# A change to a kernel

A Trainium2 kernel in raw Bass. Each change is traced through the code before it is run; then its result is given, and at the end why.

## The inputs

From the reference program:

~~~python
D_MODEL = 1024
BATCH = 1
SEQ = 256
DEPTH = 4
CTX_LEN = 256
GRID_W = 64
N_MIXERS = 3
WIDTH = D_MODEL
POOL_WINDOWS = (2, 4, 8, 16)
N_POOL_GROUPS = 4
POOL_GROUP = WIDTH // N_POOL_GROUPS
HEAD_DIM = 64
N_HEADS = WIDTH // HEAD_DIM
WIN_ROWS_MAX = 8
WIN_COLS = 16
CONV_WIDTH = 3
EPS = 1e-6
N_POOL_LAYERS = (DEPTH + 2) // 3
N_NA_LAYERS = (DEPTH + 1) // 3
N_CONV_LAYERS = DEPTH // 3
DEPTH_2 = 2
CHUNK = 64
D_HEAD = 64
QBLOCK = 128
ROPE_THETA = 10000.0
A_HEADS = 4
A_DV = 2 * D_HEAD
B_HEADS = 8
B_LOOKBACK = 8
B_BAND = (B_LOOKBACK + 1) * CHUNK
B_MAX_REL = 256
B_REL_SIZE = CHUNK + B_MAX_REL
C_HEADS = 4
C_DV = 2 * D_HEAD
N_BRANCH = 3
D_FF = 2816
A_QK = A_HEADS * 2 * D_HEAD
A_V = A_HEADS * A_DV
B_QKV = B_HEADS * D_HEAD
C_QK = C_HEADS * D_HEAD
C_V = C_HEADS * C_DV
SPLITS = (A_QK, A_QK, A_V, B_QKV, B_QKV, B_QKV, C_QK, C_QK, C_V, C_V, N_BRANCH * D_MODEL)
IN_COLS = sum(SPLITS)
_drawn_inputs = setup_inputs
def setup_inputs(seed=0):
    out = dict(first_inputs(seed))
    for name, value in second_inputs(seed + 1).items():
        if name != "x":
            out[name + "_2"] = value
    return out
def setup_inputs(seed=0):
    import zlib
    import numpy as np
    out = dict(_drawn_inputs(seed))
    spreads = {}
    factors = {'norm_g': 2.746,
     'na_rpb': 8.0,
     'conv_db': 8.0,
     'ffn1_norm_2': 3.905,
     'a_q_norm_2': 7.157,
     'a_k_norm_2': 6.998,
     'a_lambda_k1_2': 3.426,
     'a_subln_2': 13.165,
     'b_q_norm_2': 8.0,
     'b_k_norm_2': 8.0,
     'c_out_norm_2': 6.845,
     'ffn2_norm_2': 3.981,
     'b_rel_bias_2': 3.465}
    for name, (base, spread) in spreads.items():
        noise = np.random.default_rng([zlib.crc32(name.encode()), seed]).standard_normal(out[name].shape)
        drawn = base * np.exp(spread * noise) if base else spread * noise
        out[name] = __import__('jax').numpy.asarray(drawn.astype(out[name].dtype))
    for name, factor in factors.items():
        out[name] = (out[name] * factor).astype(out[name].dtype)
    return out
~~~

## The kernel

This version passes the check below. Parts that the changes do not touch are left out, as marked.

~~~python
from contextlib import ExitStack
import concourse.bass as bass
from concourse import mybir
F32 = mybir.dt.float32
F32R = mybir.dt.float32r
ALU = mybir.AluOpType
ACT = mybir.ActivationFunctionType
AX = mybir.AxisListType
P = 128
D = 1024
SEQ = 256
NT = SEQ // P
KC = D // P
EPS = 1e-6
DEPTH = 4
HD = 64
GRID_W = 64
NA_HEADS = 16
RPB_C = 31
RPB_HEAD = 15 * RPB_C
LAYERS = 2
FF = 2816
FF_PAIRS, FF_REST = 5, 256
# ... lines 24 to 30 left out
ADA_COLS = 6
ADA_FIRST = 4
ADA_PAIRED = 10
ADA_ORDER = (0, 2, 1, 3) + tuple(range(4, DEPTH * ADA_COLS))
ADA_AT = {"p0_in": {5: 4, 7: 5, 9: 6, 11: 7, 13: 8, 15: 9},
          "na_in": {5: 10, 7: 11, 9: 12, 11: 13, 13: 14, 15: 15, 17: 16, 19: 17},
          "cv_in": {5: 18, 9: 19, 13: 20, 26: 21}, "p3_in": {5: 22, 11: 23}}
ADA_SUMMED = (5, 7, 9) + tuple(range(10, DEPTH * ADA_COLS))
# ... lines 39 to 42 left out
C_COND, C_FFN1, C_MIX, C_FFN2, C_PSCALE, C_DW, C_DB, C_ADAB, C_NORMG = 0, 16, 32, 48, 64, 80, 104, 112, 208
NCOL = 240
AQ, AK, AV, BQ, BK, BV, CQ, CK, CV, CG, GATES = 0, 512, 1024, 1536, 2048, 2560, 3072, 3328, 3584, 4096, 4608
NA_COLS, NA_CTX, CTX_RES = 4096, 8192, 12288
POOL_COLS = 2048
# ... lines 48 to 50 left out
NA_ROW = 7680
# ... lines 52 to 64 left out
MIX_TURNS = ((AK, 4), (AK + 256, 6), (AQ, 0), (AQ + 256, 2), (BK, 12), (BK + 256, 14), (BQ, 8), (BQ + 256, 10), (CK, 18), (CQ, 16))
MIX_TURN_AT = {11: (0, 1), 13: (2, 3), 17: (4, 5), 19: (6, 7), 31: (8, 9)}
MIX_UNITS, MIX_SOFT, MIX_FIRST = 10, 8, 16
MIX_Y = {1: (41, 4, 8, 12), 0: (45, 6, 0, 4), 2: (49, 4, 16, 20)}
MERGED_BANK = (0, 1, 4, 5)
# ... lines 70 to 77 stand in the diff
G0, B0, GN = {}, {}, {}
_g = _b = 0
for _name, _ng, _nb in PLAN:
    G0[_name], B0[_name], GN[_name] = _g, _b, _ng
# ... lines 82 to 85 left out
def ada_of(stage, n):
    return {g - 4 * n: a for g, a in ADA_AT.get(stage, {}).items() if g // 4 == n}
# ... lines 88 to 90 left out
    def one(self, what):
        self.n += 1
        self.marks[self.name, what] = self.n
        return 1
    def count(self, what):
        return self.marks.get((self.name, what), 1)
def on(base, step, i):
    return base if i is None else i * step + base
def free(ap, dims, at=0):
    return bass.AP(ap.tensor, ap.offset + at, [list(ap.ap[0])] + [list(d) for d in dims])
def program(nc, I, out, marks):
    na_rows = nc.dram_tensor("na_rows", (GRID_W, NA_ROW), F32, kind="Internal").ap()
    rel_rows = nc.dram_tensor("rel_rows", (LAYERS, P, REL_PITCH), F32, kind="Internal").ap()
    with ExitStack() as ctx:
        def sb(name, shape, dt=F32):
            return ctx.enter_context(nc.sbuf_tensor(name, shape, dt))
        def sem(name):
            return ctx.enter_context(nc.semaphore(name))
# ... lines 109 to 121 stand in the diff
        na_mask = sb("na_mask", [P, SEQ])
        cols = sb("cols", [P, NCOL])
        mods = sb("mods", [P, DEPTH * 24, 2])
# ... lines 125 to 129 left out
        mix_cols = sb("mix_cols", [P, 8])
        lam = sb("lam", [P, 8])
        stat = sb("stat", [P, 64])
# ... lines 133 to 142 stand in the diff
        ada_in = [[sem(f"ada_in{u}{k}") for k in range(4)] for u in range(2)]
        ada_used, ada_turned, ada_read = sem("ada_used"), sem("ada_turned"), sem("ada_read")
# ... lines 145 to 147 left out
        group_used = sem("group_used")
        acc_free = [sem("acc_free0"), sem("acc_free1")]
        param_in, x_in, ctx_in, const_in = sem("param_in"), sem("x_in"), sem("ctx_in"), sem("const_in")
        bias_in = [sem("bias_in0"), sem("bias_in1")]
        scratch_in, rel_in = sem("scratch_in"), sem("rel_in")
        bias_masked = sem("bias_masked")
        table_in = sem("table_in")
# ... lines 155 to 157 left out
        pe_done, act_done, dve_done = sem("pe_done"), sem("act_done"), sem("dve_done")
        pe_s, act_s, dve_s, part_s = (Signal(x, n, marks) for x, n in ((pe_done, "pe"), (act_done, "act"), (dve_done, "dve"), (ada_part, "part")))
        def reads(b, i=None):
            return on(b // 2 + 2, 1, i)
# ... lines 162 to 169 left out
        def ada_sum(a, c, dims, at=0):
            return free(qt[:, 0:1, 0:1], dims, 16 * SEQ + 2 * P + (c if conditions(a) > 1 else a % 2) * 512 + at)
        def ada_bank(b, n, tiles):
            return bank_of_tile(b - 1, 3 - n if tiles > NT else 3)
        def bank_of_tile(b, t):
            return 2 * (b % 2) + t % 2 + 4 * (t // 2)
        def qk_lo_at(chunk):
            base, width = ((0, NA_COLS), (D, NA_COLS), (NA_CTX, 2048))[chunk // 8]
            return base + (chunk % 2) * width + (chunk % 8) // 2 * SEQ, width
        def qk_lo(chunk, rows, at, n):
            o, _ = qk_lo_at(chunk)
            return proj_r[rows, o + at:o + at + n]
        def qk_lo_pair(k):
            o, width = qk_lo_at(2 * k)
# ... lines 184 to 186 left out
        def na_rows_of(u, dims, at=0):
            where, o = ((full, 0), (full, 1024), (proj, CTX_RES))[u % 3]
# ... lines 189 to 202 left out
            return (1, 0, 1)[j // 4]
        def hidden_ready(engine, name, l, j):
# ... lines 205 to 211 stand in the diff
            else:
                engine.wait_ge(pe_done, pe_s.count(("sum", stage, t, nb)))
        def x_made(engine, stage, t, nb):
            if t == 1:
                engine.wait_ge(acc_free[(B0[stage] + nb) % 2], reads(B0[stage] + nb))
            else:
                engine.wait_ge(dve_done, dve_s.count(("x", stage, t, nb)))
# ... lines 219 to 226 left out
        def end_of(stage):
            return G0[stage] + GN[stage] - 1
        def pj(col, n, width, t=None, at=0, p0=0, p1=P):
            base = proj[p0:p1, 0:1]
            if t is None:
                return free(base, [[width, NT], [1, n]], at + col)
            return free(base, [[1, n]], at + t * width + col)
        block = ctx.enter_context(nc.Block())
        @block.sync
        def _(sp):
# ... lines 237 to 245 left out
            def ada_weights(a):
                v = I["ada_w"][ADA_ORDER[a] // ADA_COLS].rearrange("(c p) n -> p c n", p=P)
                for k in range(4):
                    before = a - 2 if a <= ADA_PAIRED else a - 1
# ... lines 250 to 408 left out
        def _(act):
            parts = [0]
            def split(n, i=None):
                for _ in range(n):
                    s = parts[0]
                    g = s
                    if g >= GROUPS:
                        return
                    act.wait_ge(raw_in[g % SLOTS], on(16 * (g // SLOTS + 1), 16, i))
                    act.activation(w_hi[:, g % SLOTS, :], raw[:, g % SLOTS, :],
                                   ACT.Copy).then_inc(hi_done, 1)
                    parts[0] += 1
            def load(dst, src, s):
                act.dma_start(dst, src).then_inc(s, 16)
# ... lines 423 to 442 left out
            def rms_halves(key, prev, t):
# ... lines 444 to 449 left out
                act.activation(rstat[:, t:t + 1], stat[:, 2 * t + 1:2 * t + 2], ACT.Sqrt, bias=stat[:, 8 + t:9 + t],
                               scale=1.0 / D).then_inc(act_done, act_s.one(("rms", key, t)))
# ... lines 452 to 506 left out
            def after_half(key, prev, k, gain):
# ... lines 508 to 510 left out
                rows_normed(key, 0)
                split(1)
# ... lines 513 to 525 stand in the diff
                    o = s * 1024 + nb * 512
# ... lines 527 to 533 stand in the diff
                        load(free(qt[:, 0:1, 0:1], [[1, D]]), bass.AP(I["final_g"].tensor, 0, [[0, P], [1, D]]), final_gain_in)
# ... lines 535 to 574 stand in the diff
                               ACT.Copy, scale=0.125 if k < 4 else 1.0).then_inc(act_done, act_s.one(("qk_hi", "na", k)))
            def na_z_high(k):
                act.wait_ge(dve_done, dve_s.count(("na_z", k)))
                act.wait_ge(group_used, end_of("na_in") + 1)
                act.activation(xt_hi[0][:, 2 * k:2 * k + 2, :], ps[:, NA_Z_BANK[k], :].rearrange("p (c n) -> p c n", c=2),
                               ACT.Copy).then_inc(act_done, act_s.one(("xhi", "naz", 0, k)))
            def na_gate(n):
                g = G0["na_in"] + 4 * n
                act.wait_ge(group_used, g + 4)
                act.activation(pj(3 * D + (n - 6) * 512, 512, NA_COLS), ps[:, 0:2, :], ACT.Tanh,
                               scale=0.5).then_inc(act_done, act_s.one(("na_tanh", n)))
# ... lines 586 to 708 left out
                def pair_of(n):
                    return ps[:, 2 * ((b + n) % 2):2 * ((b + n) % 2) + 2, :]
# ... lines 711 to 887 left out
        def _(pe):
            held, turned = {}, set()
            def read_out(bank):
                if bank in held:
                    reader, what = held.pop(bank)
                    pe.wait_ge(reader.sem, reader.count(what))
            def mm3(o, t, chunk, hi, lo, start, stop, s=None):
                s, at = t // 2 if s is None else s, slice((t % 2) * P, (t % 2 + 1) * P)
                h, c = xt_hi[s][:, chunk, at], xt_lo[s][:, chunk, at]
                pe.matmul(o, h, hi, start=start, stop=False)
                pe.matmul(o, h, lo, start=False, stop=False)
                return pe.matmul(o, c, hi, start=False, stop=stop)
            def bank_of(b, t):
                return 2 * (b % 2) + t % 2 + 4 * (t // 2)
            def weights(g, i=None):
                pe.wait_ge(lo_done, on(g + 1, 8, i))
                return g % SLOTS
            def ada_products(a, bank):
                for k in range(4):
                    pe.wait_ge(ada_in[ada_place(a)][k], ada_loads(a))
                    for c in range(2):
                        m = 2 * k + c
                        for j in range(4):
                            last = pe.matmul(ps[32 * j:32 * j + 32, bank, 0:P], cond[:, m, :],
                                             free(ada_slot(k, a), [[P, 4], [1, 32]], c * 512 + 32 * j), start=m == 0, stop=m == KC - 1)
                    last.then_inc(ada_used, 1)
            def ada_total(a, bank):
                n = conditions(a)
                pe.wait_ge(ada_used, 4 * a + 4)
                for j in range(4):
                    for c in range(n):
                        last = pe.matmul(ps[32 * j:32 * j + 32, bank, 0:P], pick[:, 1 - c:33 - c], ada_sum(a, c, [[P, 4], [1, 32]], 32 * j),
                                         start=c == 0, stop=c == n - 1)
                last.then_inc(ada_totalled, 1)
# ... lines 922 to 1034 left out
            def blocks(stage, n, nw, key, tiles=(0, 1)):
                g, b = G0[stage], B0[stage]
                ada = [ada_of(stage, j) for j in range(n)]
# ... lines 1038 to 1055 left out
            def last_chunks(stage, key, k0, k1, tiles, place, then, buf=None):
                g, b = G0[stage], B0[stage]
                turn_at = k0 + (1 if stage[0] in "fm" else 2)
                for t in tiles:
                    for nb in range(2):
                        for k in range(k0, k1):
# ... lines 1062 to 1066 left out
                                    x_made(pe, stage, 3, 1)
                                turn_tile(then, 0)
# ... lines 1069 to 1076 stand in the diff
                                last.then_inc(group_used, 1)
                        if t != tiles[-1] or nb == 0:
                            last.then_inc(pe_done, pe_s.one(("sum", stage, t, nb)))
            def turn(key, s, k, src, reader, first=0, bank=None):
                if bank is None:
                    bank = 4 + (k + first) % 4
                read_out(bank)
                for c in range(2):
                    for t in range(NT):
                        last = pe.transpose(ps[:, bank, c * SEQ + t * P:c * SEQ + (t + 1) * P], src(t, c), ident[:])
                last.then_inc(pe_done, pe_s.one(("tp", key, s, k)))
                held[bank] = reader
            def gates(key, l, s=0):
                for nb in range(2):
                    bank = gate_bank(key, s, nb)
                    read_out(bank)
                    for c in range(4):
                        col = mods[:, 24 * l + 16 + nb * 4 + c, s:s + 1]
                        last = pe.transpose(ps[:, bank, c * P:(c + 1) * P], free(col, [[0, P]]), ident[:])
                    last.then_inc(pe_done, pe_s.one(("gate", key, s, nb)))
# ... lines 1097 to 1115 stand in the diff
                                lo, hi = ((0, P + POOL_REACH), (P - POOL_REACH, SEQ))[t]
                                last = pe.matmul(ps[:, bank, c * SEQ + lo:c * SEQ + hi],
                                                 pj((2 * k + c) * P, P, POOL_COLS, t=t, at=s * 2 * POOL_COLS),
                                                 free(bias[:, 0:1], [[1, hi - lo]], k * 512 + t * SEQ + lo), start=t == 0, stop=t == 1,
# ... lines 1120 to 1158 stand in the diff
                                       w_lo[:, s, nb * 512:(nb + 1) * 512], k == 0, False)
                    if some[-1] == tiles[-1]:
# ... lines 1161 to 1172 stand in the diff
                    for k in range(4):
                        out_group(k, (2, 3))
                last_chunks(name + "_out", name + "z", 4, 8, (2, 3, 0, 1)[-2 * streams:], lambda k: k, "na" if streams > 1 else "f10")
# ... lines 1176 to 1396 left out
                        pe.wait_ge(reader.sem, reader.count(("qt", l, k)))
# ... lines 1398 to 1529 left out
        def _(dve):
# ... lines 1531 to 1537 left out
            dve.wait_ge(pe_done, pe_s.count("cols"))
            dve.tensor_copy(cols[:], ps[:, 4, 0:NCOL]).then_inc(dve_done, dve_s.one("cols"))
            dve.wait_ge(dve_done, dve_s.count("cols"))
            dve.wait_ge(act_done, act_s.count("cond"))
            def ada_block(a, bank):
                n, to = conditions(a), 4 * ADA_ORDER[a]
                if a in ADA_SUMMED:
                    dve.wait_ge(ada_totalled, ADA_SUMMED.index(a) + 1)
                else:
                    dve.wait_ge(ada_used, 4 * a + 4)
                if a > 1:
                    dve.wait_ge(ada_read, a - 1)
                dve.transpose(ps[:, bank, P:2 * P], ps[:, bank, 0:P]).then_inc(ada_turned, 1)
# ... lines 1551 to 1557 stand in the diff
                for c in range(n):
                    for m in range(KC):
                        k, half = m // 2, m % 2
                        w, scale = ada_slot(k, a)[:, half * 512:(half + 1) * 512], cond[:, m, c:c + 1]
                        if half == 0 and c == 0:
                            dve.wait_ge(ada_in[ada_place(a)][k], ada_loads(a))
                        if c + m:
                            before = (c, m - 1) if m else (c - 1, KC - 1)
                            if before[1] % 2 and before[0] == n - 1:
                                dve.wait_ge(ada_used, 4 * a + (before[1] + 1) // 2)
                            else:
                                dve.wait_ge(ada_part, part_s.count((a, *before)))
                        if m == 0:
                            last = dve.tensor_scalar(acc, w, scale, None, ALU.mult)
                        else:
                            to = acc if m < KC - 1 else ada_sum(a, c, [[1, 512]])
                            last = dve.scalar_tensor_tensor(out=to, in0=w, scalar=scale, in1=acc, op0=ALU.mult, op1=ALU.add)
                        if half and c == n - 1:
# ... lines 1576 to 1588 stand in the diff
            def ada_beside(stage, n, tiles):
                ada_sums(stage, n, tiles)
                ada_turns(stage, n, tiles)
# ... lines 1592 to 1596 left out
            def layer_gains(l):
                dve.wait_ge(ada_read, ADA_COLS * l + 4)
                for c in range(2 if l < 2 else 1):
                    dve.scalar_tensor_tensor(
                        out=gains[:, l, c, :], in0=mods[:, 24 * l + 8:24 * l + 16, c], scalar=1.0,
                        in1=cols[:, C_NORMG + 8 * l:C_NORMG + 8 * l + 8], op0=ALU.add, op1=ALU.mult).then_inc(dve_done, dve_s.one(("gains", l, c)))
                dve.wait_ge(dve_done, dve_s.count(("gains", l, 1 if l < 2 else 0)))
            def first_gains(half):
                dve.wait_ge(ada_read, 2 * half + 2)
# ... lines 1606 to 1625 left out
            def scaled_tile(key, t, scale, shift, half=None):
                n = KC // units_of(t)
                some = range(units_of(t)) if half is None else units_of_half(t, half)
# ... lines 1629 to 1637 left out
            def full_units(key, t, units, scale, shift):
                n = KC // units_of(t)
                for u in units:
                    dve.wait_ge(pe_done, pe_s.count(("tp", key, t, u)))
# ... lines 1642 to 1644 left out
                    last.then_inc(dve_done, dve_s.one(("full", key, t, u)))
            def low_of_tile(key, t, u, n):
                dve.wait_ge(act_done, act_s.count(("xhi", key, t, u)))
                at = (slice(None), slice(u * n, (u + 1) * n), slice((t % 2) * P, (t % 2 + 1) * P))
                dve.tensor_tensor(xt_lo[t // 2][at], ps[:, turn_bank(key, t, u), 0:n * P].rearrange("p (c n) -> p c n", c=n),
                                  xt_hi[t // 2][at].bitcast(F32), ALU.subtract).then_inc(dve_done, dve_s.one(("xt", key, t, u)))
            def low_of_normed(key, t, gain, unit=None):
                for u in range(4) if unit is None else (unit,):
                    dve.wait_ge(act_done, act_s.count(("xhi", key, t, u)))
                    for f in (2 * u, 2 * u + 1):
                        last = dve.scalar_tensor_tensor(
                            out=xt_lo[0][:, f, t * P:(t + 1) * P], in0=ps[:, turn_bank(key, t, u), (f % 2) * P:(f % 2 + 1) * P],
                            scalar=cols[:, gain + f:gain + f + 1], in1=xt_hi[0][:, f, t * P:(t + 1) * P].bitcast(F32),
                            op0=ALU.mult, op1=ALU.subtract)
# ... lines 1659 to 1669 stand in the diff
                                         scalar=scale, in1=qk_hi[:, 2 * k:2 * k + 2, :].bitcast(F32), op0=ALU.mult,
                                         op1=ALU.subtract).then_inc(dve_done, dve_s.one(("qk_lo", key, k)))
            def pair_of(b, s=0):
                k = 4 * s + 2 * (b % 2)
                return ps[:, k:k + 2, :]
            def bank_of(b, t):
                return 2 * (b % 2) + t % 2 + 4 * (t // 2)
            def gated_sum(stage, key, t, nb):
# ... lines 1678 to 1686 left out
                if t == 1:
                    last.then_inc(acc_free[(B0[stage] + nb) % 2], 1)
# ... lines 1689 to 1721 left out
            def after_half(key, prev, factor, gain):
# ... lines 1723 to 1730 left out
                x_made(dve, prev, 1, 1)
                normed(key, 1)
# ... lines 1733 to 1766 stand in the diff
                    ada_beside("na_in", n, 4)
                    if n == 5:
                        for k in NA_EARLY:
                            low_of_qk("na", k, 0.125 if k < 4 else 1.0)
                    dve.wait_ge(group_used, g + 4 * n + 3 + 1)
# ... lines 1772 to 1775 left out
                def values(u):
                    dve.wait_ge(pe_done, pe_s.count(("na_out", u)))
                    dve.tensor_copy(pj((u // 4) * SEQ + (u % 2) * P, P, NA_COLS, t=(u // 2) % 2),
                                    ps[:, na_out_bank(u), 0:P]).then_inc(dve_done, dve_s.one(("na_o", u)))
                def turned(u):
                    dve.wait_ge(pe_done, pe_s.count(("na_t", u, 0)))
                    if u >= 2:
                        dve.wait_ge(pe_done, pe_s.count(("na_out", u - 2)))
# ... lines 1784 to 1812 left out
                def z_low(k):
                    dve.wait_ge(act_done, act_s.count(("xhi", "naz", 0, k)))
                    dve.tensor_tensor(xt_lo[0][:, 2 * k:2 * k + 2, :], ps[:, NA_Z_BANK[k], :].rearrange("p (c n) -> p c n", c=2),
                                      xt_hi[0][:, 2 * k:2 * k + 2, :].bitcast(F32), ALU.subtract)\
                       .then_inc(dve_done, dve_s.one(("xt", "naz", 0, k)))
# ... lines 1818 to 1861 left out
                def z_made(n):
                    dve.wait_ge(group_used, g + 4 * n + 3 + 1)
                    dve.wait_ge(acc_free[(b + n - 1) % 2], reads(b + n - 1))
                    dve.tensor_tensor(rows_of(n - 1), rows_of(n - 1), pair_of(b + n), ALU.mult).then_inc(acc_free[(b + n) % 2], 1)
# ... lines 1866 to 1895 left out
                    dve.tensor_tensor(v, v, free(proj[:, 0:1], [[1, 512]], CONV_Y + k * 512), ALU.mult)                       .then_inc(dve_done, dve_s.one(("full", "cvp", 0, k)))
# ... lines 1897 to 2311 left out
    first = np.clip(c[:P, None] - 8, 0, GRID_W - 16)
# ... lines 2313 to 2336 left out
    for _ in range(2):
# ... lines 2338 to 2343 left out
~~~

## The check

Each version is built for the chip and then run in the instruction-level simulator with its race detector on. The run must end, and the outputs must be finite and agree with the reference within bounds. A version can fail by a data race, a semaphore race, a deadlock, NaN or inf, wrong values, a read of memory that it has not written, or a refusal by the build. The simulator fills memory that was never written with NaN and refuses most reads of bytes that still belong to an earlier tile.

## Change 1, to the kernel above

~~~diff
--- before.py
+++ after.py
@@ -70,8 +70,8 @@
 MIX_SCRATCH, MIX_DECAY = GATES, GATES + 2560
 MIX_STAT = (16, 0, 48, 32)
 Y_STAT = 48
-PLAN = [("p0_in", 16, 4), ("p0_grp", 2, 2), ("p0_out", 8, 2), ("na_in", 32, 8), ("na_out", 8, 2),
-        ("cv_in", 32, 8), ("cv_out", 8, 2), ("p3_in", 16, 4), ("p3_grp", 2, 2), ("p3_out", 8, 2)]
+PLAN = [("p0_in", 16, 4), ("p0_grp", 2, 0), ("p0_out", 8, 2), ("na_in", 32, 8), ("na_out", 8, 2),
+        ("cv_in", 32, 8), ("cv_out", 8, 2), ("p3_in", 16, 4), ("p3_grp", 2, 0), ("p3_out", 8, 2)]
 for _l in range(LAYERS):
     PLAN += [(f"f1_in{_l}", 44, 11), (f"f1_down{_l}", 22, 2), (f"mix_in{_l}", 60, 15), (f"branch{_l}", 12, 6),
              (f"mix_out{_l}", 8, 2), (f"f2_in{_l}", 44, 11), (f"f2_down{_l}", 22, 2)]
@@ -109,13 +109,11 @@
         raw = sb("raw", [P, SLOTS, SLOT])
         w_hi = sb("w_hi", [P, SLOTS, SLOT], F32R)
         w_lo = nc.alloc_sbuf_tensor_at("w_lo", [P, SLOTS, SLOT], F32R, offset=nc.lookup_mloc(raw).addr)
-        xt_hi = [sb("xt_hi", [P, KC, SEQ], F32R)]
-        xt_lo = [sb("xt_lo", [P, KC, SEQ], F32R)]
+        act_rows = sb("act_rows", [P, 2 * KC + 24, SEQ])
         full = sb("full", [P, 2048])
         x_res = sb("x_res", [P, NT, D])
         proj = sb("proj", [P, NT * IN_COLS])
         bias = sb("bias", [P, 3072])
-        qt = sb("qt", [P, 24, SEQ])
         pt = sb("pt", [P, 2048])
         ident = sb("ident", [P, P])
         diag_mask = sb("diag_mask", [P, 2 * P])
@@ -133,10 +131,9 @@
         rstat = sb("rstat", [P, 64])
         eps = sb("eps", [P, 1])
         warm = sb("warm", [P, 16])
-        where = nc.lookup_mloc(qt).addr
-        xt_hi.append(nc.alloc_sbuf_tensor_at("xt_hi_ctx", [P, KC, SEQ], F32R, offset=where))
-        xt_lo.append(nc.alloc_sbuf_tensor_at("xt_lo_ctx", [P, KC, SEQ], F32R, offset=where + KC * SEQ * 4))
-        qk_hi = nc.alloc_sbuf_tensor_at("qk_hi", [P, 24, SEQ], F32R, offset=where)
+        act_rows_r = nc.alloc_sbuf_tensor_at("act_rows_r", [P, 2 * KC + 24, SEQ], F32R, offset=nc.lookup_mloc(act_rows).addr)
+        xt_hi, xt_lo = ([act_rows_r[:, (2 * s + low) * KC:(2 * s + low + 1) * KC, :] for s in range(2)] for low in range(2))
+        qt, qk_hi = act_rows[:, 2 * KC:2 * KC + 24, :], act_rows_r[:, 2 * KC:2 * KC + 24, :]
         proj_r = nc.alloc_sbuf_tensor_at("proj_r", [P, NT * IN_COLS], F32R, offset=nc.lookup_mloc(proj).addr)
         ps = ctx.enter_context(nc.psum_tensor("ps", [P, 8, 512], F32))
         raw_in = [sem(f"raw_in{s}") for s in range(SLOTS)]
@@ -205,7 +202,24 @@
             b = B0[f"{name}_in{l}"] + (2 * (j // 2) + 1 if j < 2 * FF_PAIRS else 2 * FF_PAIRS)
             engine.wait_ge(acc_free[b % 2], reads(b))
         def gate_bank(key, s, nb):
-            return nb if key[0] == "p" and s == 0 else 4 + nb
+            return nb if key == "p3" else 4 + 2 * s + nb
+        def pooled_bank(streams, k, s):
+            return s if streams > 1 else (4, 6, 5, 7)[k]
+        def pool_features(f, streams):
+            if streams > 1:
+                return 4 + f % 4, [[1, 512]]
+            return pooled_bank(1, f // 2, 0), [[1, 512]]
+        def pool_gate(f, streams, n=512):
+            width = SEQ * streams
+            per = 1024 // width
+            return free(proj[:, 0:1], [[1, n]], f // per * POOL_COLS + D + f % per * width)
+        def both_streams(chunk, low=False):
+            return free(act_rows_r[:, KC * low + chunk, 0:1], [[2 * KC * SEQ, 2], [1, SEQ]])
+        def grouped(engine, name, f):
+            if f in (3, 7):
+                engine.wait_ge(group_used, G0[name + "_grp"] + f // 4 + 1)
+            else:
+                engine.wait_ge(pe_done, pe_s.count(("gp", name, f)))
         def sum_made(engine, stage, t, nb):
             if t == 1 and nb == 1:
                 engine.wait_ge(group_used, end_of(stage) + 1)
@@ -513,13 +527,6 @@
                 high_of_normed(key, 0, prev, gain)
                 rms_halves(key, prev, 1)
                 high_of_normed(key, 1, prev, gain)
-            def high_of_psum(key, s, n, slot0=0, last=None, first=0):
-                for k in range(n):
-                    act.wait_ge(pe_done, pe_s.count(("tp", key, s, k)))
-                    if last is not None:
-                        act.wait_ge(group_used, last + 1)
-                    act.activation(xt_hi[s][:, slot0 + 2 * k:slot0 + 2 * k + 2, :], ps[:, 4 + (k + first) % 4, :].rearrange(
-                        "p (c n) -> p c n", c=2), ACT.Copy).then_inc(act_done, act_s.one(("xhi", key, s, k)))
             def gate_rows(key, s=0):
                 for nb in range(2):
                     act.wait_ge(pe_done, pe_s.count(("gate", key, s, nb)))
@@ -527,7 +534,27 @@
                     act.activation(pt[:, o:o + 512], ps[:, gate_bank(key, s, nb), :], ACT.Copy).then_inc(act_done, act_s.one(("gate", key, s, nb)))
             def pool_layer(name, j, streams):
                 g, b = G0[name + "_in"], B0[name + "_in"]
-                for n in range(4):
+                def pooled_high(k):
+                    for s in range(streams):
+                        act.wait_ge(pe_done, pe_s.count(("tp", name + "d", s, k)))
+                        act.wait_ge(group_used, g + 12 + k + 1)
+                        act.activation(xt_hi[s][:, 2 * k:2 * k + 2, :], ps[:, pooled_bank(streams, k, s), :].rearrange("p (c n) -> p c n", c=2),
+                                       ACT.Copy).then_inc(act_done, act_s.one(("xhi", name + "d", s, k)))
+                def gate_silu(n, q):
+                    bk = 2 * ((b + n) % 2) + 4 * q
+                    return act.activation(pool_gate(4 * (n - 2) + 2 * q, streams, 1024), ps[:, bk:bk + 2, :], ACT.Silu)
+                def high_of_z(f):
+                    act.wait_ge(dve_done, dve_s.count(("full", name + "z", f)))
+                    grouped(act, name, f | 1)
+                    bank, _ = pool_features(f, streams)
+                    scale = cols[:, C_PSCALE + 8 * j + f:C_PSCALE + 8 * j + f + 1]
+                    if streams > 1:
+                        act.activation(both_streams(f), ps[:, bank, :].rearrange("p (s n) -> p s n", s=2), ACT.Copy,
+                                       scale=scale).then_inc(act_done, act_s.one(("xhi", name + "z", f)))
+                    else:
+                        act.activation(xt_hi[0][:, f, :], ps[:, bank, f % 2 * SEQ:(f % 2 + 1) * SEQ], ACT.Copy,
+                                       scale=scale).then_inc(act_done, act_s.one(("xhi", name + "z", f)))
+                for n in range(3):
                     if streams == 1 and n == 0:
                         split(1)
                         load(free(bias[:, 0:1], [[1, 2048]]), I["bands"], table_in)
@@ -535,40 +562,42 @@
                         split(3)
                     else:
                         split(4 if n else 2)
-                    if n == 2 and streams > 1:
-                        load(na_rows[:, 0:NA_HEADS * RPB_HEAD], bass.AP(I["na_rpb"].tensor, 0, [[0, GRID_W], [1, NA_HEADS * RPB_HEAD]]),
-                             scratch_in)
-                    if n >= 2:
+                    if n == 2:
+                        if streams > 1:
+                            load(na_rows[:, 0:NA_HEADS * RPB_HEAD], bass.AP(I["na_rpb"].tensor, 0, [[0, GRID_W], [1, NA_HEADS * RPB_HEAD]]),
+                                 scratch_in)
                         act.wait_ge(group_used, g + 4 * n + 3 + 1)
-                        for s in range(streams):
-                            bk = 4 * s + 2 * ((b + n) % 2)
-                            ins = act.activation(pj(D + (n - 2) * 512, 512, POOL_COLS, at=s * 2 * POOL_COLS),
-                                                 ps[:, bk:bk + 2, :], ACT.Silu)
-                        ins.then_inc(acc_free[(b + n) % 2], 1)
-                for s in range(streams):
-                    high_of_psum(name + "d", s, 4, last=end_of(name + "_in"))
+                        for q in range(streams):
+                            last = gate_silu(2, q)
+                        last.then_inc(acc_free[b % 2], 1)
+                pooled_high(0)
                 split(2)
-                def high_of_z(s, k):
-                    act.wait_ge(pe_done, pe_s.count(("tp", name + "z", s, k)))
-                    act.wait_ge(group_used, end_of(name + "_grp") + 1)
-                    for c in range(2):
-                        f = 2 * k + c
-                        last = act.activation(xt_hi[s][:, f, :], ps[:, 4 + k, c * SEQ:(c + 1) * SEQ], ACT.Copy,
-                                              scale=cols[:, C_PSCALE + 8 * j + f:C_PSCALE + 8 * j + f + 1])
-                    last.then_inc(act_done, act_s.one(("xhi", name + "z", s, k)))
-                high_of_z(0, 0)
-                high_of_z(0, 1)
-                gate_rows(name, 0)
-                high_of_z(0, 2)
-                high_of_z(0, 3)
+                pooled_high(1)
+                split(2)
+                pooled_high(2)
                 if streams > 1:
+                    act.wait_ge(group_used, g + 16)
+                    gate_silu(3, 1).then_inc(act_done, act_s.one(("silu", name)))
+                    pooled_high(3)
+                    gate_silu(3, 0).then_inc(acc_free[(b + 1) % 2], 1)
+                    high_of_z(0)
                     split(1)
-                    for k in range(4):
-                        high_of_z(1, k)
+                    high_of_z(1)
+                    high_of_z(2)
+                    split(1)
+                    for f in range(3, 8):
+                        high_of_z(f)
+                    gate_rows(name, 0)
                     gate_rows(name, 1)
-                    split(3)
                 else:
-                    split(4)
+                    gate_rows(name, 0)
+                    act.wait_ge(group_used, g + 16)
+                    pooled_high(3)
+                    gate_silu(3, 0).then_inc(acc_free[(b + 1) % 2], 1)
+                    split(2)
+                    for f in range(8):
+                        high_of_z(f)
+                split(4)
             def na_high(k):
                 act.wait_ge(pe_done, pe_s.count(("tp", "naq", 0, k)))
                 act.activation(qk_hi[:, 2 * k:2 * k + 2, :], ps[:, NA_TURN_BANK[k], :].rearrange("p (c n) -> p c n", c=2),
@@ -1069,8 +1098,7 @@
                             if t == tiles[0] and nb == 0:
                                 pe.wait_ge(lo_done, g + k + 1)
                                 if k % 2 == 0:
-                                    for st in range(len(tiles) // 2):
-                                        pe.wait_ge(dve_done, dve_s.count(("xt", key, st, k // 2)))
+                                    pe.wait_ge(dve_done, dve_s.count(("xt", key, 0, k // 2)))
                             last = mm3(ps[:, bank_of(b + nb, t), :], t, place(k), w_hi[:, s, nb * 512:(nb + 1) * 512],
                                        w_lo[:, s, nb * 512:(nb + 1) * 512], False, k == k1 - 1, buf)
                             if t == tiles[-1] and nb == 1:
@@ -1097,19 +1125,46 @@
                     held[bank] = (act_s, ("gate", key, s, nb))
             def pool_layer(name, l, streams):
                 tiles = range(2 * streams)
-                blocks(name + "_in", 4, 512, name, tiles)
-                bi = B0[name + "_in"]
-                if l:
-                    pe.wait_ge(table_in, 16)
-                    pe.wait_ge(ada_read, DEPTH * ADA_COLS)
-                else:
-                    pe.wait_ge(const_in, 64)
-                    pe.wait_ge(ada_read, max(ADA_AT["p0_in"].values()) + 1)
-                for s in range(streams):
+                stage = name + "_in"
+                gi, bi = G0[stage], B0[stage]
+                blocks(stage, 2, 512, name, tiles)
+                def streams_product(o, weights_of, chunk, start, stop):
+                    high, low = (both_streams(chunk), both_streams(chunk, True)) if streams > 1 else (xt_hi[0][:, chunk, :], xt_lo[0][:, chunk, :])
+                    pe.matmul(o, weights_of(w_hi), high, start=start, stop=False, skip_group_check=True)
+                    pe.matmul(o, weights_of(w_lo), high, start=False, stop=False, skip_group_check=True)
+                    return pe.matmul(o, weights_of(w_hi), low, start=False, stop=stop, skip_group_check=True)
+                def feature_block(n, between={}):
+                    b, g, ada, before = bi + n, gi + 4 * n, ada_of(stage, n), max(ada_of(stage, n - 1).values(), default=None)
+                    pe.wait_ge(acc_free[b % 2], reads(b - 2))
                     for k in range(4):
-                        bank = 4 + k
-                        if streams > 1 and s == 0 and k in (0, 2):
-                            pe.wait_ge(acc_free[(bi + 2 + k // 2) % 2], reads(bi + 2 + k // 2))
+                        s = weights(g + k)
+                        if k in ada and ada[k] not in ADA_SUMMED:
+                            if streams > 1:
+                                pe.wait_ge(acc_free[(b - 1) % 2], reads(b - 1))
+                            if min(ada) < k:
+                                pe.wait_ge(ada_read, ada[k])
+                            ada_products(ada[k], bank_of(b - 1, 3))
+                        for j in range(4):
+                            if before is not None and (k, j) == ((0, 2) if streams > 1 else (1, 0)):
+                                pe.wait_ge(ada_read, before + 1)
+                            if streams > 1 and (k, j) == (3, 3):
+                                for i, a in enumerate(ada.values()):
+                                    if a in ADA_SUMMED:
+                                        ada_total(a, ada_bank(b, i, 4))
+                            o = ps[:, bank_of(b, j), :] if streams > 1 else ps[:, bank_of(b, j // 2), j % 2 * SEQ:(j % 2 + 1) * SEQ]
+                            for c in range(2):
+                                first = k == 0 and c == 0 and (streams > 1 or j % 2 == 0)
+                                last = streams_product(o, lambda w: w[:, s, c * 512 + j * P:c * 512 + (j + 1) * P], 2 * k + c, first, k == 3 and c == 1)
+                        last.then_inc(group_used, 1)
+                        if k in between:
+                            between[k]()
+                    if streams == 1:
+                        for i, a in enumerate(ada.values()):
+                            if a in ADA_SUMMED:
+                                ada_total(a, ada_bank(b, i, 2))
+                def pooled(k):
+                    for s in range(streams):
+                        bank = pooled_bank(streams, k, s)
                         read_out(bank)
                         for c in range(2):
                             for t in range(NT):
@@ -1120,39 +1175,56 @@
                                                  skip_group_check=True)
                         last.then_inc(pe_done, pe_s.one(("tp", name + "d", s, k)))
                         held[bank] = (dve_s, ("xt", name + "d", s, k))
-                g, b = G0[name + "_grp"], B0[name + "_grp"]
-                for h in range(2):
-                    s = weights(g + h)
-                    pe.wait_ge(acc_free[(bi + 2 + h) % 2], reads(bi + 2 + h))
-                    for t in tiles:
-                        if t % 2 == 0:
-                            pe.wait_ge(dve_done, dve_s.count(("xt", name + "d", t // 2, 2 * h + 1)))
-                        if t == NT and h == 0:
-                            for bank in range(4, 8):
-                                read_out(bank)
-                        for pg in range(2):
-                            for c in range(2):
-                                w = slice(pg * 512 + c * 256, pg * 512 + c * 256 + 256)
-                                last = mm3(ps[:, bank_of(b + h, t), pg * 256:pg * 256 + 256], t, 2 * (2 * h + pg) + c,
-                                           w_hi[:, s, w], w_lo[:, s, w], c == 0, c == 1)
-                    last.then_inc(group_used, 1)
-                def turn_z(s, k):
-                    turn(name + "z", s, k, lambda t, c: pj((2 * k + c) * P, P, POOL_COLS, t=t, at=s * 2 * POOL_COLS),
-                         (dve_s, ("xt", name + "z", s, k)))
-                pe.wait_ge(acc_free[b % 2], reads(b))
-                turn_z(0, 0)
-                turn_z(0, 1)
-                gates(name, l)
-                pe.wait_ge(acc_free[(b + 1) % 2], reads(b + 1))
-                turn_z(0, 2)
-                turn_z(0, 3)
+                def first_pooled():
+                    pe.wait_ge(acc_free[bi % 2], reads(bi + 2))
+                    if streams > 1:
+                        pe.wait_ge(const_in, 64)
+                    else:
+                        pe.wait_ge(table_in, 16)
+                        pe.wait_ge(ada_read, DEPTH * ADA_COLS)
+                    pooled(0)
+                def third_pooled():
+                    pooled(2)
+                    if streams == 1:
+                        gates(name, l)
+                feature_block(2)
+                feature_block(3, {0: first_pooled, 1: lambda: pooled(1), 2: third_pooled, 3: lambda: pooled(3)})
+                g = G0[name + "_grp"]
+                for f in range(8):
+                    k = f // 2
+                    if f % 4 == 0:
+                        s = weights(g + f // 4)
+                    if f % 2 == 0:
+                        for st in range(streams):
+                            pe.wait_ge(dve_done, dve_s.count(("xt", name + "d", st, k)))
+                    bank, _ = pool_features(f, streams)
+                    if streams > 1:
+                        if f == 0:
+                            pe.wait_ge(ada_read, max(ADA_AT["p0_in"].values()) + 1)
+                        if f == 2:
+                            pe.wait_ge(act_done, act_s.count(("silu", name)))
+                        read_out(bank)
+                        o = ps[:, bank, :]
+                    else:
+                        if f % 2 == 0:
+                            read_out(bank)
+                        o = ps[:, bank, f % 2 * SEQ:(f % 2 + 1) * SEQ]
+                    for c in range(2):
+                        at = k % 2 * 512 + c * SEQ + f % 2 * P
+                        last = streams_product(o, lambda w: w[:, s, at:at + P], 2 * k + c, c == 0, c == 1)
+                    if f in (3, 7):
+                        last.then_inc(group_used, 1)
+                    else:
+                        last.then_inc(pe_done, pe_s.one(("gp", name, f)))
+                    held[bank] = (dve_s, ("xt", name + "z", 0, k) if f % 2 else ("xte", name, f))
                 go, bo = G0[name + "_out"], B0[name + "_out"]
-                read_out(0)
-                read_out(1)
+                pe.wait_ge(acc_free[(bi + 1) % 2], reads(bi + 3))
+                for bank in range(4):
+                    read_out(bank)
                 def out_group(k, some):
                     s = weights(go + k) if some[0] == 0 else (go + k) % SLOTS
-                    if k % 2 == 0:
-                        pe.wait_ge(dve_done, dve_s.count(("xt", name + "z", some[0] // 2, k // 2)))
+                    if some[0] == 0:
+                        pe.wait_ge(dve_done, dve_s.count(("xt", name + "z", 0, k // 2) if k % 2 else ("xte", name, k)))
                     for t in some:
                         for nb in range(2):
                             last = mm3(ps[:, bank_of(bo + nb, t), :], t, k, w_hi[:, s, nb * 512:(nb + 1) * 512],
@@ -1161,12 +1233,8 @@
                         last.then_inc(group_used, 1)
                 for k in range(4):
                     out_group(k, (0, 1))
-                    if streams > 1:
-                        if k < 2:
-                            turn_z(1, 2 * k)
-                            turn_z(1, 2 * k + 1)
-                        if k == 2:
-                            gates(name, l, 1)
+                    if streams > 1 and k in (1, 2):
+                        gates(name, l, k - 1)
                 if streams > 1:
                     for bank in range(4, 8):
                         read_out(bank)
@@ -1551,7 +1619,7 @@
                 dve.wait_ge(ada_turned, a + 1)
                 dve.tensor_tensor(mods[:, to:to + 4, 0:n], free(ps[:, bank, 0:1], [[32, 4], [1, n]], P),
                                   free(cols[:, 0:1], [[1, 4], [0, n]], C_ADAB + to), ALU.add).then_inc(ada_read, 1)
-            def ada_summed(a, bank):
+            def ada_summed(a, bank, between=None):
                 acc, n = ps[:, bank, :], conditions(a)
                 dve.wait_ge(ada_read, a - 1)
                 dve.wait_ge(ada_used, 4 * a)
@@ -1576,13 +1644,15 @@
                             last.then_inc(ada_used, 1)
                         else:
                             last.then_inc(ada_part, part_s.one((a, c, m)))
-            def ada_sums(stage, n, tiles):
+                    if c == 0 and between is not None:
+                        between()
+            def ada_sums(stage, n, tiles, between=None):
                 b, some = B0[stage] + n, list(ada_of(stage, n).values())
                 if some:
                     dve.wait_ge(acc_free[(b - 1) % 2], reads(b - 1))
                 for i, a in enumerate(some):
                     if a in ADA_SUMMED:
-                        ada_summed(a, ada_bank(b, i, tiles))
+                        ada_summed(a, ada_bank(b, i, tiles), between)
             def ada_turns(stage, n, tiles):
                 for i, a in enumerate(ada_of(stage, n).values()):
                     ada_block(a, ada_bank(B0[stage] + n, i, tiles))
@@ -1659,11 +1729,6 @@
                     last.then_inc(dve_done, dve_s.one(("xt", key, t, u)))
             def modulated(l):
                 return (lambda s, f: gains[:, l, s, f:f + 1]), (lambda s, f: mods[:, 24 * l + f, s:s + 1])
-            def low_of_psum(key, s, n, slot0=0, first=0):
-                for k in range(n):
-                    dve.wait_ge(act_done, act_s.count(("xhi", key, s, k)))
-                    dve.tensor_tensor(xt_lo[s][:, slot0 + 2 * k:slot0 + 2 * k + 2, :], ps[:, 4 + (k + first) % 4, :].rearrange(
-                        "p (c n) -> p c n", c=2), xt_hi[s][:, slot0 + 2 * k:slot0 + 2 * k + 2, :].bitcast(F32), ALU.subtract).then_inc(dve_done, dve_s.one(("xt", key, s, k)))
             def low_of_qk(key, k, scale):
                 dve.wait_ge(act_done, act_s.count(("qk_hi", key, k)))
                 dve.scalar_tensor_tensor(out=qk_lo_pair(k), in0=ps[:, NA_TURN_BANK[k], :].rearrange("p (c n) -> p c n", c=2),
@@ -1733,34 +1798,47 @@
                 low_of_normed(key, 1, gain)
             def pool_layer(name, l, j, streams):
                 g, b = G0[name + "_in"], B0[name + "_in"]
-                for n in range(4):
+                def pooled_low(k):
+                    for s in range(streams):
+                        dve.wait_ge(act_done, act_s.count(("xhi", name + "d", s, k)))
+                        dve.tensor_tensor(xt_lo[s][:, 2 * k:2 * k + 2, :], ps[:, pooled_bank(streams, k, s), :].rearrange("p (c n) -> p c n", c=2),
+                                          xt_hi[s][:, 2 * k:2 * k + 2, :].bitcast(F32), ALU.subtract).then_inc(dve_done, dve_s.one(("xt", name + "d", s, k)))
+                def z_made(f):
+                    grouped(dve, name, f)
+                    dve.wait_ge(acc_free[(b + f // 4) % 2], reads(b + 2 + f // 4))
+                    bank, _ = pool_features(f, streams)
+                    v = ps[:, bank, :] if streams > 1 else ps[:, bank, f % 2 * SEQ:(f % 2 + 1) * SEQ]
+                    dve.tensor_tensor(v, v, pool_gate(f, streams, SEQ * streams), ALU.mult).then_inc(dve_done, dve_s.one(("full", name + "z", f)))
+                def z_low(f):
+                    dve.wait_ge(act_done, act_s.count(("xhi", name + "z", f)))
+                    bank, _ = pool_features(f, streams)
+                    scale = cols[:, C_PSCALE + 8 * j + f:C_PSCALE + 8 * j + f + 1]
+                    if streams > 1:
+                        last = dve.scalar_tensor_tensor(out=both_streams(f, True), in0=ps[:, bank, :].rearrange("p (s n) -> p s n", s=2), scalar=scale,
+                                                        in1=both_streams(f).bitcast(F32), op0=ALU.mult, op1=ALU.subtract)
+                    else:
+                        last = dve.scalar_tensor_tensor(out=xt_lo[0][:, f, :], in0=ps[:, bank, f % 2 * SEQ:(f % 2 + 1) * SEQ], scalar=scale,
+                                                        in1=xt_hi[0][:, f, :].bitcast(F32), op0=ALU.mult, op1=ALU.subtract)
+                    last.then_inc(dve_done, dve_s.one(("xt", name + "z", 0, f // 2) if f % 2 else ("xte", name, f)))
+                for n in range(3):
                     ada_beside(name + "_in", n, 2 * streams)
                     if n < 2:
                         dve.wait_ge(group_used, g + 4 * n + 3 + 1)
                         for s in range(streams):
                             last = dve.tensor_copy(pj(n * 512, 512, POOL_COLS, at=s * 2 * POOL_COLS), pair_of(b + n, s))
                         last.then_inc(acc_free[(b + n) % 2], 1)
-                for s in range(streams):
-                    low_of_psum(name + "d", s, 4)
-                g2, b2 = G0[name + "_grp"], B0[name + "_grp"]
-                for h in range(2):
-                    dve.wait_ge(group_used, g2 + h + 1)
-                    dve.wait_ge(acc_free[(b + 2 + h) % 2], reads(b + 2 + h))
-                    for s in range(streams):
-                        at = s * 2 * POOL_COLS
-                        last = dve.tensor_tensor(pj(h * 512, 512, POOL_COLS, at=at), pair_of(b2 + h, s),
-                                                 pj(D + h * 512, 512, POOL_COLS, at=at), ALU.mult)
-                    last.then_inc(acc_free[(b2 + h) % 2], 1)
-                for s in range(streams):
-                    for k in range(4):
-                        dve.wait_ge(act_done, act_s.count(("xhi", name + "z", s, k)))
-                        for c in range(2):
-                            f = 2 * k + c
-                            last = dve.scalar_tensor_tensor(
-                                out=xt_lo[s][:, f, :], in0=ps[:, 4 + k, c * SEQ:(c + 1) * SEQ],
-                                scalar=cols[:, C_PSCALE + 8 * j + f:C_PSCALE + 8 * j + f + 1], in1=xt_hi[s][:, f, :].bitcast(F32),
-                                op0=ALU.mult, op1=ALU.subtract)
-                        last.then_inc(dve_done, dve_s.one(("xt", name + "z", s, k)))
+                pooled_low(0)
+                ada_sums(name + "_in", 3, 2 * streams, lambda: pooled_low(1))
+                if streams == 1:
+                    pooled_low(1)
+                pooled_low(2)
+                ada_turns(name + "_in", 3, 2 * streams)
+                pooled_low(3)
+                for f in range(8):
+                    z_made(f)
+                    if f:
+                        z_low(f - 1)
+                z_low(7)
             def na_layer():
                 g, b = G0["na_in"], B0["na_in"]
                 for n in range(6):
~~~

### Trace

1. The diff, in order.
   - PLAN: `p0_grp` and `p3_grp` go from 2 accumulator blocks to 0.
   - SBUF: `act_rows` (40 rows of 256) replaces `xt_hi`, `xt_lo` and `qt`; `act_rows_r` aliases it.
   - Helpers: `gate_bank`, `pooled_bank`, `pool_features`, `pool_gate`, `both_streams`, `grouped`.
   - ACT: `high_of_psum` goes; `pool_layer` gains `pooled_high`, `gate_silu`, a per-feature `high_of_z`, and moved splits.
   - PE: `last_chunks` loses its per-stream wait. `feature_block` produces gates feature-major, pooling runs between groups of block 3, and the group product is feature-major.
   - DVE: a `between` hook in `ada_summed`; `pooled_low`, `z_made`, `z_low`.

2. Do the aliases move data? Rows 0..7 are hi of stream 0, 8..15 lo, 16..23 hi of stream 1, 24..31 lo. `qt` is rows 16..39. The old context tiles also sat at the start of `qt` and 8 rows on. `both_streams` steps 2*8*256 = 4096 elements, from row r to row r+16. Sizes are unchanged at 40 KiB per partition, so the layout holds.

3. Do the block counts still agree? p0_in is blocks 0..3, p0_out now 4..5. Two blocks and two `acc_free` increments disappear together, and parity is kept. The increments are block 0 and 1 by DVE copies, block 2 by `last.then_inc(acc_free[b % 2], 1)`, block 3 by `gate_silu(3, 0)...acc_free[(b + 1) % 2]`. `p3_in` starts at 26, also even. One increment per block remains.

4. Are gates stored where they are read? With streams 2, `pool_gate` has width 512 and per 2: f=0 lands at 1024, f=2 at 3072, f=7 at 3*2048+1024+512 = 7680. With streams 1, f=0 is at 1024 and f=4 at 3072. The x columns use 0..1023 of each 2048 row, so nothing overlaps. The silu output is a flat 1024 run and its input is two banks of 512; element counts agree.

5. Start flags in `feature_block(2)`, streams 1: j=0 and j=1 share bank 0. Only j=0 starts. By the Trainium skill's PSUM page a start clears the bits of the whole bank, so j=1 overwrites on its first product and accumulates after. In the group product f=1 starts in the bank of f=0, but f=0 is already complete, and a start leaves data alone. Values hold.

6. p0, block 3: PE does group 0, then waits for `reads(bi + 2)`, then pools into banks 0 and 1. Ada 8 goes to bank 5 and ada 9 to bank 4, both after block 2 is read. DVE does `pooled_low(0)`, the c=0 half of ada 9, `pooled_low(1)`, c=1, `pooled_low(2)`. PE's `pooled(2)` needs low(1), and `ada_total(9)` at (3,3) needs `ada_used` 40, which c=1 supplies. No cycle closes. ACT overwrites chunks 2k, 2k+1 only after `g + 12 + k + 1`, when block 3 has used them.

7. Can the moved splits starve PE? For p0, splits before `gate_rows(name, 1)` are 2+4+4+2+2+1+1 = 16. PE reaches those gates after `out_group(2)`, which needs 21 split groups, so 5 must be ahead on entry. The entry code is left out. The stage has 26 groups and 20 splits both before and after the change, which is consistent with 6 ahead; p3 has 26 and 22, consistent with 4. No starvation is shown.

8. The p0 group product uses one bank per feature: 4+f%4. f=0 waits for `ada_read` 10, f=2 for `silu` on banks 6 and 7, f=4 for `xte` of f=0. DVE and ACT take turns through `full` and `xhi`, each feature in its own bank. Output banks 0..3 wait for block 3's last read and for the pooled readers. The removed context wait in `last_chunks` is covered because `("xt", name + "z", 0, k)` now follows a write covering both streams.

9. The p3 group product packs two features per bank: `pooled_bank(1, f // 2, 0)` gives banks 4,4,6,6,5,5,7,7, with halves chosen by `f % 2 * SEQ`. The question is whether all engines on a bank take turns. PE takes `read_out(bank)` only at even f, then issues f=1 into columns 256..511 of bank 4 straight after f=0. DVE's `z_made(0)` calls `grouped(dve, name, f)` with f=0, so it waits only for `("gp", name, 0)`, then reads and writes columns 0..255 of bank 4. Its other wait, on `acc_free`, counts the block 2 silu and says nothing about f=1. `pooled_low(3)` before it traces back to `pooled(3)`, which PE issues ahead of f=0. Thus PE's f=1 write and DVE's f=0 access to bank 4 are unordered. PE may be ahead in practice, since f=0..5 do not need `pooled_low(3)`.

10. ACT against DVE in the same bank: `high_of_z(0)` waits for `full` of 0 and, through `grouped(act, name, f | 1)`, for PE's f=1. It then reads columns 0..255 of bank 4. DVE runs `z_made(0)`, then, since `if f:` skips a low part, `z_made(1)`, which reads and writes columns 256..511 of bank 4. Nothing in `z_made(1)` waits for `xhi` of 0; only the later `z_low(0)` does. The increment that releases ACT also precedes DVE's next instruction in the bank. For f=2, 3 in bank 6 the pattern recurs. The skill's PSUM page states that ScalarE and VectorE on one bank and quadrant collide even at disjoint columns. Both instructions cover all 128 partitions.

11. Could a middle trip hide it? `z_low(1)` waits for `xhi` of 1, but after `z_made(2)` in bank 6. `z_made(3)` then follows `z_low(1)`, while ACT may be reading f=2 in bank 6. The pair stays open. In p0 the same order is harmless because of one feature per bank.

12. Remaining places: p3 gates use banks 0 and 1 after `reads(bi + 2)`, while block 3 uses 2 and 3. Pooled banks 4,6,5,7 come after `ada_read` 24, which frees ada banks 5 and 7. Both hold.

13. Weighing: values, allocation and waiting chains trace through on the printed lines. The open places are both in p3: DVE `z_made(odd f)` beside ACT `high_of_z(f - 1)` in one bank, likely to overlap in time, and PE's odd feature beside DVE's even one, possible only. The expected first report is a PSUM bank conflict on bank 4 during the p3 group product. The residual chance lies in a detector that compares only bytes.

Verdict before the run: it fails with a data race (chance of passing: 35 in 100).

### Result

The version failed with a data race.

~~~text
PsumBankConflict: PSUM bank conflict (core 0): DVE READ(ps) and the earlier PE WRITE(ps) both use PSUM bank 4, partitions 0-31, and nothing orders them: the earlier instruction is PE instruction #3094 and engine DVE is only synchronized with PE instructions through #3088.
Prior Instruction I-8116 :  PE Matmult out=[dt.float32@ps_set+2304:[[4096, 128], [1, 256]]] in=[dt.float32r@act_rows_r_50_set+2304:[[10240, 128], [1, 256]], dt.float32r@w_hi_set+2432:[[8192, 128], [1, 128]]] start_tensor_calc=False stop_tensor_calc=True tile_size=(128, 128) tile_position=(0, 0)  update:S[pe_done]++1
Current Instruction I-14940 : DVE TensorTensor wait:S[acc_free0]>=16 out=[dt.float32@ps_set+2048:[[4096, 128], [1, 256]]] in=[dt.float32@ps_set+2048:[[4096, 128], [1, 256]], dt.float32@proj_set+1024:[[15360, 128], [1, 256]]] op=AluOpType.mult  update:S[dve_done]++1
~~~

## Trying a fix

Steps 9 and 10 found it: ps offset 2304 is feature 1, 2048 feature 0, both bank 4. A repair can order PE, DVE, ACT and DVE per pair when `streams` is 1; `z_low` of an even feature beside ACT's odd `high_of_z` is the same slip.

~~~diff
--- before.py
+++ after.py
@@ -545,5 +545,5 @@
                     return act.activation(pool_gate(4 * (n - 2) + 2 * q, streams, 1024), ps[:, bk:bk + 2, :], ACT.Silu)
                 def high_of_z(f):
-                    act.wait_ge(dve_done, dve_s.count(("full", name + "z", f)))
+                    act.wait_ge(dve_done, dve_s.count(("full", name + "z", f if streams > 1 else f | 1)))
                     grouped(act, name, f | 1)
                     bank, _ = pool_features(f, streams)
@@ -1805,5 +1805,5 @@
                                           xt_hi[s][:, 2 * k:2 * k + 2, :].bitcast(F32), ALU.subtract).then_inc(dve_done, dve_s.one(("xt", name + "d", s, k)))
                 def z_made(f):
-                    grouped(dve, name, f)
+                    grouped(dve, name, f if streams > 1 else f | 1)
                     dve.wait_ge(acc_free[(b + f // 4) % 2], reads(b + 2 + f // 4))
                     bank, _ = pool_features(f, streams)
@@ -1811,5 +1811,5 @@
                     dve.tensor_tensor(v, v, pool_gate(f, streams, SEQ * streams), ALU.mult).then_inc(dve_done, dve_s.one(("full", name + "z", f)))
                 def z_low(f):
-                    dve.wait_ge(act_done, act_s.count(("xhi", name + "z", f)))
+                    dve.wait_ge(act_done, act_s.count(("xhi", name + "z", f if streams > 1 else f | 1)))
                     bank, _ = pool_features(f, streams)
                     scale = cols[:, C_PSCALE + 8 * j + f:C_PSCALE + 8 * j + f + 1]
~~~

In p3 each bank now passes from PE's pair to DVE's two products, ACT's two high parts and DVE's two low parts. No cycle closes: `z_low(f - 1)` follows `z_made(f)`, so an even feature's low part waits for an ACT read whose product is already issued. PE's eight features need only pooled low parts. Counts and p0 stay. The remaining risk is a later p3 or left-out fault that this stop hid. Chance of passing: 82 in 100.

The patched version passed the check.

The pass confirms that the three waits together order every bank of the p3 group product; no run tested any of them alone, and the patched version was not run on a chip. It cures the fault and gives up DVE's even product during PE's odd feature. "PE's eight features need only pooled low parts" is false: `s = weights(g + f // 4)` also waits for split weights, whose low parts are made in left-out lines.

## Why change 1 failed

The Trainium skill's PSUM page decides the case: two engines on one bank and quadrant need an order, even at disjoint columns. Before the change, one signal covered each shared bank: `high_of_z` raised `xhi` after both halves, and the low part waited for it. On a chip, such accesses give `PSUM_COLLISION` and wrong reads where they overlap in time, and a VectorE write that meets a TensorE write is mostly dropped.

The trace in hindsight. Step 9 decided it: it names the reported pair, bank and missing wait. Step 13 is false twice. Its claim that the waiting chains trace through "on the printed lines" goes too far, since step 7 needed left-out ones. Its "possible only" for the reported pair is a guess at timing, which the report neither bears out nor refutes: it shows a missing order, not an overlap in time. "The open places are both in p3" undercounts: there is a third, since `full` of 1 releases `high_of_z(1)` while `z_low(0)` waits only for `xhi` of 0. The ACT pair of step 10 and this third pair are real by the code, but no run reported them. The patched version has none of the three. The doubt about a detector that "compares only bytes" is settled: for two engines in PSUM it works by bank and quadrant. Step 7 rested on left-out entry code; the pass of the patched version, with the same splits, supports it.

To carry over. When a change packs two separately signalled results into one PSUM bank and quadrant, check that any two accesses there by different engines are ordered, reads included, even where their columns are disjoint.
